# Attention softmax schedule rearranged across the scalar and vector engines, with the last modulation units reordered for the tensor engine

A Trainium2 kernel in raw Bass, reviewed for correctness before it was run.

## The reference

~~~python
import jax, jax.numpy as jnp
from jax import lax
import numpy as np
D_MODEL = 1024
BATCH = 1
SEQ = 256
DEPTH = 2
GRID_W = 64
CTX_LEN = 256
NA_HEADS = 8
NA_HEAD_DIM = 64
NA_WIDTH = NA_HEADS * NA_HEAD_DIM
NA_KR_MAX = 8
NA_KC = 16
SC_WIDTH = D_MODEL - NA_WIDTH
SC_CONV_W = 3
IN_WIDTH = 3 * NA_WIDTH + 3 * SC_WIDTH
CONF_CONV_W = 31
N_EXPERTS = 16
N_GROUPS = 4
EXPERTS_PER_GROUP = N_EXPERTS // N_GROUPS
TOP_K = 2
EXPERT_FF = 512
N_EVEN = (DEPTH + 1) // 2
N_ODD = DEPTH // 2
EPS = 1e-6
kernel_name = "hybrid_natten_shortconv_conformer_grouped_moe_dit"
def rms_norm(x, g):
    xf = x.astype(jnp.float32)
    y = xf * lax.rsqrt(jnp.mean(xf * xf, axis=-1, keepdims=True) + EPS)
    return (y * g.astype(jnp.float32)).astype(x.dtype)
def layer_norm(x, g, b):
    xf = x.astype(jnp.float32)
    mu = jnp.mean(xf, axis=-1, keepdims=True)
    var = jnp.mean(jnp.square(xf - mu), axis=-1, keepdims=True)
    y = (xf - mu) * lax.rsqrt(var + EPS) * g.astype(jnp.float32) + b.astype(jnp.float32)
    return y.astype(x.dtype)
def modulate(h, shift, scale):
    return h * (1 + scale) + shift
def depthwise_conv(x, w):
    k, ch = w.shape
    return lax.conv_general_dilated(
        x, w[:, None, :].astype(x.dtype), window_strides=(1,),
        padding=[((k - 1) // 2, k // 2)],
        dimension_numbers=("NWC", "WIO", "NWC"), feature_group_count=ch)
def split_heads(t):
    return t.reshape(t.shape[0], t.shape[1], NA_HEADS, NA_HEAD_DIM)
def neighbourhood_attention(q, k, v, k_ctx, v_ctx, rpb):
    b, s, h, dh = q.shape
    rows = s // GRID_W
    kr = min(NA_KR_MAX, rows)
    scale = dh ** -0.5
    qg = q.reshape(b, rows, GRID_W, h, dh)
    kg = k.reshape(b, rows, GRID_W, h, dh)
    vg = v.reshape(b, rows, GRID_W, h, dh)
    cols = np.arange(GRID_W)
    col_start = np.clip(cols - NA_KC // 2, 0, GRID_W - NA_KC)
    col_idx = col_start[:, None] + np.arange(NA_KC)[None, :]
    dc = col_idx - cols[:, None] + (NA_KC - 1)
    rpb_c = rpb.astype(jnp.float32)[:, :, dc]
    def row_block(r):
        rs = jnp.clip(r - kr // 2, 0, rows - kr)
        q_r = lax.dynamic_index_in_dim(qg, r, axis=1, keepdims=False)
        k_rows = lax.dynamic_slice_in_dim(kg, rs, kr, axis=1)
        v_rows = lax.dynamic_slice_in_dim(vg, rs, kr, axis=1)
        k_nb = k_rows[:, :, col_idx]
        v_nb = v_rows[:, :, col_idx]
        dr = rs + jnp.arange(kr) - r + (NA_KR_MAX - 1)
        bias = jnp.transpose(rpb_c[:, dr], (0, 2, 1, 3))
        s_loc = jnp.einsum("bwhd,brwkhd->bhwrk", q_r, k_nb).astype(jnp.float32) * scale + bias[None]
        s_loc = s_loc.reshape(b, h, GRID_W, kr * NA_KC)
        s_ctx = jnp.einsum("bwhd,blhd->bhwl", q_r, k_ctx).astype(jnp.float32) * scale
        p = jax.nn.softmax(jnp.concatenate([s_loc, s_ctx], axis=-1), axis=-1).astype(v.dtype)
        p_loc = p[..., :kr * NA_KC].reshape(b, h, GRID_W, kr, NA_KC)
        p_ctx = p[..., kr * NA_KC:]
        return (jnp.einsum("bhwrk,brwkhd->bwhd", p_loc, v_nb)
                + jnp.einsum("bhwl,blhd->bwhd", p_ctx, v_ctx))
    out = lax.map(row_block, jnp.arange(rows))
    return jnp.transpose(out, (1, 0, 2, 3, 4)).reshape(b, s, h * dh)
def context_attention(q, k, v):
    b, l, h, dh = q.shape
    s = jnp.einsum("blhd,bmhd->bhlm", q, k).astype(jnp.float32) * dh ** -0.5
    p = jax.nn.softmax(s, axis=-1).astype(v.dtype)
    return jnp.einsum("bhlm,bmhd->blhd", p, v).reshape(b, l, h * dh)
SPLITS = [NA_WIDTH, 2 * NA_WIDTH, 3 * NA_WIDTH, 3 * NA_WIDTH + SC_WIDTH, 3 * NA_WIDTH + 2 * SC_WIDTH]
def even_mixer(hx, hc, w_in, rpb, conv_w, w_out, ctx_live):
    q, k, v, gb, gc, hb = jnp.split(hx @ w_in, SPLITS, axis=-1)
    if ctx_live:
        qc, k_c, v_c, gbc, gcc, hbc = jnp.split(hc @ w_in, SPLITS, axis=-1)
    else:
        k_c, v_c = jnp.split(hc @ w_in[:, NA_WIDTH:3 * NA_WIDTH], 2, axis=-1)
    k_c, v_c = split_heads(k_c), split_heads(v_c)
    a_x = neighbourhood_attention(split_heads(q), split_heads(k), split_heads(v), k_c, v_c, rpb)
    b_x = gb * depthwise_conv(gc * hb, conv_w)
    y_x = jnp.concatenate([a_x, b_x], axis=-1) @ w_out
    if not ctx_live:
        return y_x, None
    a_c = context_attention(split_heads(qc), k_c, v_c)
    b_c = gbc * depthwise_conv(gcc * hbc, conv_w)
    y_c = jnp.concatenate([a_c, b_c], axis=-1) @ w_out
    return y_x, y_c
def conformer_conv(h, pw1_w, pw1_b, dw_w, dw_b, ln_g, ln_b, pw2_w, pw2_b):
    a, g = jnp.split(h @ pw1_w + pw1_b, 2, axis=-1)
    u = a * jax.nn.sigmoid(g)
    u = depthwise_conv(u, dw_w) + dw_b
    u = jax.nn.silu(layer_norm(u, ln_g, ln_b))
    return u @ pw2_w + pw2_b
def route(t, router_w, router_b):
    n = t.shape[0]
    scores = jax.nn.sigmoid((t @ router_w).astype(jnp.float32))
    sel = (scores + router_b.astype(jnp.float32)).reshape(n, N_GROUPS, EXPERTS_PER_GROUP)
    grp_score = jnp.sum(lax.top_k(sel, TOP_K)[0], axis=-1)
    g_star = jnp.argmax(grp_score, axis=-1)
    in_grp = jnp.take_along_axis(sel, g_star[:, None, None], axis=1)[:, 0]
    _, loc = lax.top_k(in_grp, TOP_K)
    idx = g_star[:, None] * EXPERTS_PER_GROUP + loc
    w = jnp.take_along_axis(scores, idx, axis=-1)
    w = w / jnp.sum(w, axis=-1, keepdims=True)
    return jnp.sum(jax.nn.one_hot(idx, N_EXPERTS, dtype=jnp.float32) * w[..., None], axis=1)
def moe_ffn(h, router_w, router_b, w1, w3, w2):
    shape = h.shape
    t = h.reshape(-1, shape[-1])
    gates = route(t, router_w, router_b).astype(t.dtype)
    out = jnp.zeros_like(t)
    for e in range(N_EXPERTS):
        y = (jax.nn.silu(t @ w1[e]) * (t @ w3[e])) @ w2[e]
        out = out + gates[:, e:e + 1] * y
    return out.reshape(shape)
def setup_inputs(seed: int = 0) -> dict:
    key = jax.random.key(seed)
    ks = iter(jax.random.split(key, 32))
    nrm = lambda shape, s: jax.random.normal(next(ks), shape, jnp.float32) * s
    d = D_MODEL
    return {
        "x": nrm((BATCH, SEQ, d), 1.0),
        "c": nrm((BATCH, d), 1.0),
        "ctx": nrm((BATCH, CTX_LEN, d), 1.0),
        "c_ctx": nrm((d,), 1.0),
        "norm1_g": 1.0 + nrm((DEPTH, d), 0.02),
        "norm2_g": 1.0 + nrm((DEPTH, d), 0.02),
        "w_mod": nrm((DEPTH, d, 6 * d), 0.5 * d ** -0.5),
        "b_mod": nrm((DEPTH, 6 * d), 0.02),
        "na_w_in": nrm((N_EVEN, d, IN_WIDTH), d ** -0.5),
        "na_rpb": nrm((N_EVEN, NA_HEADS, 2 * NA_KR_MAX - 1, 2 * NA_KC - 1), 0.02),
        "sc_conv_w": nrm((N_EVEN, SC_CONV_W, SC_WIDTH), SC_CONV_W ** -0.5),
        "ab_w_out": nrm((N_EVEN, d, d), d ** -0.5),
        "cf_pw1_w": nrm((N_ODD, d, 2 * d), d ** -0.5),
        "cf_pw1_b": nrm((N_ODD, 2 * d), 0.02),
        "cf_dw_w": nrm((N_ODD, CONF_CONV_W, d), CONF_CONV_W ** -0.5),
        "cf_dw_b": nrm((N_ODD, d), 0.02),
        "cf_ln_g": 1.0 + nrm((N_ODD, d), 0.02),
        "cf_ln_b": nrm((N_ODD, d), 0.02),
        "cf_pw2_w": nrm((N_ODD, d, d), d ** -0.5),
        "cf_pw2_b": nrm((N_ODD, d), 0.02),
        "router_w": nrm((d, N_EXPERTS), d ** -0.5),
        "router_b": nrm((N_EXPERTS,), 0.01),
        "moe_w1": nrm((DEPTH, N_EXPERTS, d, EXPERT_FF), d ** -0.5),
        "moe_w3": nrm((DEPTH, N_EXPERTS, d, EXPERT_FF), d ** -0.5),
        "moe_w2": nrm((DEPTH, N_EXPERTS, EXPERT_FF, d), EXPERT_FF ** -0.5),
        "final_g": 1.0 + nrm((d,), 0.02),
    }
def reference(x, c, ctx, c_ctx, norm1_g, norm2_g, w_mod, b_mod, na_w_in, na_rpb, sc_conv_w,
              ab_w_out, cf_pw1_w, cf_pw1_b, cf_dw_w, cf_dw_b, cf_ln_g, cf_ln_b, cf_pw2_w,
              cf_pw2_b, router_w, router_b, moe_w1, moe_w3, moe_w2, final_g):
    silu_c = jax.nn.silu(c)
    silu_cc = jax.nn.silu(c_ctx)
    cs = ctx
    for i in range(DEPTH):
        j = i // 2
        even = i % 2 == 0
        ctx_live = any(m % 2 == 0 for m in range(i + 1, DEPTH))
        mx = (silu_c @ w_mod[i] + b_mod[i])[:, None, :]
        sh1, sc1, g1, sh2, sc2, g2 = jnp.split(mx, 6, axis=-1)
        hx = modulate(rms_norm(x, norm1_g[i]), sh1, sc1)
        if even or ctx_live:
            mc = silu_cc @ w_mod[i] + b_mod[i]
            csh1, csc1, cg1, csh2, csc2, cg2 = jnp.split(mc, 6, axis=-1)
            hc = modulate(rms_norm(cs, norm1_g[i]), csh1, csc1)
        if even:
            y_x, y_c = even_mixer(hx, hc, na_w_in[j], na_rpb[j], sc_conv_w[j], ab_w_out[j], ctx_live)
        else:
            conf = (cf_pw1_w[j], cf_pw1_b[j], cf_dw_w[j], cf_dw_b[j], cf_ln_g[j], cf_ln_b[j],
                    cf_pw2_w[j], cf_pw2_b[j])
            y_x = conformer_conv(hx, *conf)
            y_c = conformer_conv(hc, *conf) if ctx_live else None
        x = x + g1 * y_x
        x = x + g2 * moe_ffn(modulate(rms_norm(x, norm2_g[i]), sh2, sc2),
                             router_w, router_b, moe_w1[i], moe_w3[i], moe_w2[i])
        if ctx_live:
            cs = cs + cg1 * y_c
            cs = cs + cg2 * moe_ffn(modulate(rms_norm(cs, norm2_g[i]), csh2, csc2),
                                    router_w, router_b, moe_w1[i], moe_w3[i], moe_w2[i])
    return rms_norm(x, final_g)
_drawn_inputs = setup_inputs
def setup_inputs(seed=0):
    import zlib
    import numpy as np
    out = dict(_drawn_inputs(seed))
    spreads = {}
    factors = {'na_rpb': 64.0,
     'cf_pw1_b': 5.407,
     'cf_ln_g': 16.992,
     'cf_ln_b': 7.218,
     'cf_pw2_b': 13.894,
     'final_g': 8.093}
    for name, (base, spread) in spreads.items():
        noise = np.random.default_rng([zlib.crc32(name.encode()), seed]).standard_normal(out[name].shape)
        drawn = base * np.exp(spread * noise) if base else spread * noise
        out[name] = __import__('jax').numpy.asarray(drawn.astype(out[name].dtype))
    for name, factor in factors.items():
        out[name] = (out[name] * factor).astype(out[name].dtype)
    return out
~~~

## The kernel before

This version passed the check below.

Parts that the change does not touch are left out, as marked.

~~~python
from contextlib import ExitStack
import concourse.bass as bass
from concourse import mybir
F32 = mybir.dt.float32
F32R = mybir.dt.float32r
I32 = mybir.dt.int32
ALU = mybir.AluOpType
ACT = mybir.ActivationFunctionType
AX = mybir.AxisListType
P = 128
D = 1024
KC = D // P
SEQ = 256
CTX = 256
NT = SEQ // P
HALF = 512
GRID_W = 64
ROWS = SEQ // GRID_W
HEADS = 8
DH = 64
NA = HEADS * DH
KR_MAX = 8
KCOL = 16
SC = D - NA
TAPS = 31
PAD = (TAPS - 1) // 2
EXPERTS = 16
GROUPS = 4
PER_GROUP = EXPERTS // GROUPS
FF = 512
FC = FF // P
TILES = GROUPS + 1
EPS = 1e-6
UNIT = 1024
RAW = 8
SPL = 6
BLOCK = 256
DENSE = 2
W_EXPERT = 12
W_GROUP = PER_GROUP * W_EXPERT
MOD_BLOCK = 768
MODS = 12
C_ID, C_TRI, C_ROW, C_SLOT, C_MASK, C_PRIO = 0, P, 2 * P, 2 * P + TILES * P, 2 * P + TILES * P + TILES, 0
C_PRIO = C_MASK + GRID_W
C_FLIP = C_PRIO + GROUPS
C_LOW = C_FLIP + P
C_OFF = C_LOW + PER_GROUP ** 2
C_N = C_OFF + PER_GROUP ** 2
R_C, R_CC, R_G, R_B, R_CONV, R_PW1, R_DWB, R_LNG, R_LNB = 0, 8, 16, 24, 40, 52, 68, 76, 84
R_N = 92
R_EARLY = R_CONV
PE_TAPS = 13
BA, BB, BC, BY, BT, BX = (0, 2), (1, 3), 3, 4, 6, 7
# ... lines 54 to 60 left out
def first_stream():
    out = []
    def mod(v):
        out.extend(("mod", v, k) for k in range(KC))
    def w(name, c0, width):
        for c in range(c0, c0 + width, BLOCK):
            out.extend(("w", name, c, h) for h in range(DENSE))
    def between(name_cols, mods_, per, ahead=True):
        m = [("mod", v, k) for v in mods_ for k in range(KC)]
        first = len(out)
        for name, c0, width in name_cols:
            w(name, c0, width)
        units = out[first:]
        del out[first:]
        for u in units:
            if not ahead:
                out.append(u)
                if u is units[0]:
                    continue
            out.extend(m[:per])
            del m[:per]
            if ahead:
                out.append(u)
        out.extend(m)
    mod(0)
    mod(1)
    between([("in", NA, NA), ("in", 2 * NA, NA)], (2, 3), 2, ahead=False)
    between([("in", 0, NA), ("in", 3 * NA + SC, SC), ("in", 3 * NA + 2 * SC, SC), ("in", 3 * NA, SC)], (4, 5), 1)
    between([("out", 0, D)], (6, 7, 8), 3)
    late = out[-2 * 3 - 2:]
    del out[-2 * 3 - 2:]
    out.extend(u for u in late if u[0] == "mod")
    out.extend(u for u in late if u[0] == "w")
    mod(9)
    last, pe = [("mod", 10, k) for k in range(KC)], [("mod", 11, k) for k in range(KC)]
    out.extend(pe[:4] + last[:2] + pe[4:] + last[2:])
    return out
def by_tensor(unit):
    return unit[0] == "mod" and unit[1] in (0, 1, 11)
def second_stream():
    out = []
    for c in range(0, D, BLOCK):
        out.extend(("w", "pw1", c, h) for h in range(DENSE))
        out.extend(("w", "pw1", D + c, h) for h in range(DENSE))
    for c in range(0, D, BLOCK):
        out.extend(("w", "pw2", c, h) for h in range(DENSE))
    return out
FIRST = first_stream()
SECOND = second_stream()
PE_UNITS = sum(by_tensor(u) for u in FIRST)
def done_count(u):
    return sum(not by_tensor(x) for x in FIRST[:u + 1]) + max(0, u + 1 - len(FIRST))
def tensor_count(u):
    return sum(by_tensor(x) for x in FIRST[:u + 1])
W_FIRST = sum(u[0] == "w" for u in FIRST)
TURN_UNITS = (W_GROUP, W_GROUP)
MOE_U = (len(FIRST), len(FIRST) + GROUPS * TURN_UNITS[0] + len(SECOND))
MOE_W = (W_FIRST, W_FIRST + GROUPS * W_GROUP + len(SECOND))
SECOND_U = len(FIRST) + GROUPS * TURN_UNITS[0]
SECOND_W = W_FIRST + GROUPS * W_GROUP
assert TURN_UNITS[0] % RAW == 0 and TURN_UNITS[1] % RAW == 0 and W_GROUP % SPL == 0
def turn_stream(layer):
    out = []
# ... lines 124 to 127 left out
TURN = (turn_stream(0), turn_stream(1))
PER = {
# ... lines 130 to 145 left out
SPILL_SEMS = ("w_rounded", "w_used", "unit_done", "silu_set", "hid_set", "hid_T", "hidT_rounded", "hidT_rest",
              "y_scaled", "y_rounded", "y_rest", "scattered", "x_added")
class Turn:
    def __init__(self, L, g, sems, spill=None, spill_raw=None):
        self.L, self.g, self.sems, self.spill, self.spill_raw = L, g, sems, spill, spill_raw
    def wait(self, eng, name, k):
        per, base = (f(self.L) for f in PER[name])
        if self.spill is None:
            eng.wait_ge(self.sems[name], self.g * per + (base + k))
        elif k <= 0:
            eng.wait_ge(self.sems[name], GROUPS * per + base + k)
        else:
# ... lines 158 to 171 left out
def program(nc, x, c, ctx, c_ctx, norm1_g, norm2_g, w_mod, b_mod, na_w_in, na_rpb, sc_conv_w, ab_w_out,
            cf_pw1_w, cf_pw1_b, cf_dw_w, cf_dw_b, cf_ln_g, cf_ln_b, cf_pw2_w, cf_pw2_b, router_w, router_b,
            moe_w1, moe_w3, moe_w2, final_g, consts, bias_scratch, out):
    with ExitStack() as stack:
        def sb(name, shape, dt=F32):
            return stack.enter_context(nc.sbuf_tensor(name, shape, dt))
        def sem(name):
            return stack.enter_context(nc.semaphore(name))
# ... lines 180 to 272 left out
        ps = stack.enter_context(nc.psum_tensor("ps", [P, 8, HALF], F32))
# ... lines 274 to 391 left out
        def _(eng):
            def free(u):
                if u >= RAW:
                    last = u - RAW
                    if last < len(FIRST) and by_tensor(FIRST[last]):
                        eng.wait_ge(tensor_unit, tensor_count(last))
                    else:
                        eng.wait_ge(unit_done, done_count(last))
            def load_dense(stream, u0):
                for i, unit in enumerate(stream):
# ... lines 402 to 457 left out
        def _(eng):
# ... lines 459 to 495 left out
            for h in range(HEADS):
# ... lines 497 to 500 left out
                if 1 <= h < HEADS - 1:
                    eng.wait_ge(scores, 2 * h)
                    load_bias(h + 1)
                if h == 1:
# ... lines 505 to 518 left out
        def _(eng):
            A = nc.scalar
# ... lines 521 to 607 left out
                A.mul(qT[:, n, :], ps[:, n % 4, 0:SEQ], float(DH) ** -0.5).then_inc(proj_taken, 1)
                if n == 1:
                    copy_mod(3)
                if n % 2 == 1:
                    round_upto(14 + n + 1)
            for n in range(4):
                tile_done(eng, 16 + n)
                A.copy(gcT[:, n, :], ps[:, n % 4, 0:SEQ]).then_inc(proj_taken, 1)
                if n % 2 == 1:
                    round_upto(18 + n + 1)
            copy_mod(4)
            round_upto(24)
            for n in range(4):
                eng.wait_ge(b_set, n + 1)
                A.copy(catHi[:, 4 + n, :], gated[:, n % 2, :]).then_inc(b_rounded, 1)
            for n in range(16 + 2):
                if n < 16:
                    eng.wait_ge(biased, n + 1)
                    if n >= 2:
                        eng.wait_ge(prob_T, n - 1)
                    A.activation(prob[:, n % 2, :], ps[:, 4 + n % 2, :], ACT.Exp, bias=smx[:, 0, n % 2:n % 2 + 1],
                                 accum_out=smx[:, 1, n % 2:n % 2 + 1]).then_inc(exped, 1)
                if n == 0:
                    copy_mod(5)
                if 1 <= n <= 16:
                    m = n - 1
                    eng.wait_ge(recips, m + 1)
                    A.activation(prob[:, m % 2, :], prob[:, m % 2, :], ACT.Copy, scale=smx[:, 2, m % 2:m % 2 + 1]).then_inc(normed, 1)
                    if n % 2 == 1 and n < 12:
                        round_upto(24 + n // 2 + 1)
                    if n == 8:
                        copy_cols(6)
                    if n == 14:
                        copy_cols(7)
                    eng.wait_ge(prob_T, m + 1)
                    if m >= 2:
                        eng.wait_ge(attended, m - 1)
                    A.copy(probT[:, m % 2], ps[:, m % 2, :].rearrange("p (k n) -> p k n", k=4)).then_inc(probT_set, 1)
                if n >= 2 and (n - 2) % 4 == 3:
                    hp = (n - 2) // 4
                    eng.wait_ge(attended, n - 1)
                    A.copy(catHi[:, hp, :], ps[:, 2 + hp % 2, 0:SEQ]).then_inc(a_rounded, 1)
            eng.dma_start(brow[:], b_mod[1:2, 5 * D:6 * D]).then_inc(brow_in, 16)
            round_upto(len(dense_units))
            copy_cols(8)
            copy_cols(9)
            def experts(L):
                eng.wait_ge(x_mixed, (L + 1) * 8)
                norm(2 + 2 * L, [xres[:, 0], xres[:, 1]], [htok[:, 0], htok[:, 1]])
                if L == 0:
                    eng.wait_ge(mod_copied, spread_count(5))
                A.copy(g2keep[:], mods[:, 5 * D:6 * D]).then_inc(g2_kept, 1)
# ... lines 660 to 693 left out
                def turn(tn):
                    looped = tn.spill is None
                    for pos, (kind, j) in enumerate(tn.stream()):
                        if j == 6 and looped:
                            y_round(tn)
                        for e in range(PER_GROUP):
                            if j == W13[e] + 4 + 5:
                                silu_of(tn, e)
                            if j == HID_T[e] + 6:
                                hidT_round(tn, e)
                        if L == 0 and looped:
                            for i in range(3):
                                if j == MOD_PE[i] + 6:
# ... lines 707 to 766 left out
            for ch in range(KC):
                if ch % 2 == 0:
                    eng.wait_ge(centred, 3 + ch // 2)
                A.activation(sT[:, ch, :], cT[:, ch, :], ACT.Silu, bias=cols[:, R_LNB + ch:R_LNB + ch + 1],
                             scale=cols[:, R_LNG + ch:R_LNG + ch + 1]).then_inc(s_act, 1)
                eng.wait_ge(s_act, ch + 1)
                A.copy(sThi[:, ch, :], sT[:, ch, :]).then_inc(s_rounded, 1)
# ... lines 774 to 778 left out
        def _(eng):
            V = nc.vector
# ... lines 781 to 785 left out
            def rest_dense(u, n):
                eng.wait_ge(w_rounded, n + 1)
                V.tensor_tensor(wlo[:, n % SPL, :], raw[:, u % RAW, :], whi[:, n % SPL, :], ALU.subtract).then_inc(unit_done, 1)
            def sum_mod(u, b, k):
                eng.wait_ge(raw_in[u % RAW], 16 * (u // RAW + 1))
# ... lines 791 to 798 left out
            def upto(k):
                while nw[0] < k:
# ... lines 801 to 804 left out
                    else:
                        sum_mod(u, unit[1], unit[2])
            def units(count):
                for _ in range(count):
                    if todo:
# ... lines 810 to 818 left out
            def inv_root(n, count):
                eng.wait_ge(root, n)
                link(V.reciprocal(stat[:, 0, 0:count], stat[:, 2, 0:count]))
            def fold_gain(scale, n):
                eng.wait_ge(gb_in, 16 * n)
                V.scalar_tensor_tensor(out=scale, in0=scale, scalar=1.0, in1=gB[:], op0=ALU.add, op1=ALU.mult).then_inc(g_folded, 1)
                eng.wait_ge(g_folded, n)
            def modulated(dst, src, i, gain, shift):
# ... lines 827 to 841 left out
            def early_remainder(k):
                for i in range(2):
                    eng.wait_ge(early_rounded, 2 * k + i + 1)
                    V.tensor_tensor(hTlo[:, i, k, :], xT[i][:, k, :], hThi[:, i, k, :], ALU.subtract).then_inc(early_rest, 1)
            for k in range(KC):
                for i in range(2):
# ... lines 848 to 856 left out
            for n in range(4):
                if n % 2 == 0:
                    upto(20 + n)
                tile_done(eng, 20 + n)
                eng.wait_ge(proj_taken, 16 + n + 1)
                V.tensor_tensor(ghp[:, n, 1:SEQ + 1], ps[:, n % 4, 0:SEQ], gcT[:, n, :], ALU.mult).then_inc(proj_vec, 1)
            for n in range(4):
                if n == 0:
                    upto(24)
                eng.wait_ge(proj_vec, n + 1)
                for tap in range(3):
                    w = cols[:, R_CONV + 4 * tap + n:R_CONV + 4 * tap + n + 1]
                    src = ghp[:, n, tap:tap + SEQ]
                    if tap == 0:
                        link(V.tensor_scalar(cvT[:, n, :], src, w, None, ALU.mult))
                    else:
                        link(V.scalar_tensor_tensor(out=cvT[:, n, :], in0=src, scalar=w, in1=cvT[:, n, :], op0=ALU.mult, op1=ALU.add))
            for n in range(4):
                tile_done(eng, 24 + n)
                if n >= 2:
                    eng.wait_ge(b_rounded, n - 1)
                V.tensor_tensor(gated[:, n % 2, :], ps[:, n % 4, 0:SEQ], cvT[:, n, :], ALU.mult).then_inc(b_set, 1)
                eng.wait_ge(b_rounded, n + 1)
                V.tensor_tensor(catLo[:, 4 + n, :], gated[:, n % 2, :], catHi[:, 4 + n, :], ALU.subtract).then_inc(proj_vec, 1)
            for n in range(16 + 1):
                if n < 16:
                    h, t = n // 2, n % 2
                    eng.wait_ge(scores, n + 1)
                    V.tensor_reduce(smx[:, 0, n % 2:n % 2 + 1], ps[:, 4 + n % 2, :], AX.X, ALU.max, negate=True).then_inc(biased, 1)
                if n >= 1:
                    m = n - 1
                    eng.wait_ge(exped, m + 1)
                    if m >= 2:
                        eng.wait_ge(normed, m - 1)
                    V.reciprocal(smx[:, 2, m % 2:m % 2 + 1], smx[:, 1, m % 2:m % 2 + 1]).then_inc(recips, 1)
                    if m % 4 == 3 and m >= 4:
                        hp = m // 4 - 1
                        eng.wait_ge(a_rounded, hp + 1)
                        V.tensor_tensor(catLo[:, hp, :], ps[:, 2 + hp % 2, 0:SEQ], catHi[:, hp, :], ALU.subtract).then_inc(a_rest, 1)
                if n < 12:
                    units(2)
                elif n < 16:
                    units((2, 2, 1, 1)[n - 12])
            eng.wait_ge(a_rounded, 4)
            V.tensor_tensor(catLo[:, 3, :], ps[:, 3, 0:SEQ], catHi[:, 3, :], ALU.subtract).then_inc(a_rest, 1)
            def mix(n, base, gate, tmp, extra=None):
                blk, t = n // 2, n % 2
                cols_ = slice(blk * BLOCK, (blk + 1) * BLOCK)
                tile_done(eng, base + n)
                src = ps[:, n % 4, 0:BLOCK]
                if extra is not None:
                    link(V.tensor_tensor(tmp[:, n % 2, :], src, extra[:, cols_], ALU.add))
                    src = tmp[:, n % 2, :]
                link(V.tensor_tensor(tmp[:, n % 2, :], src, gate[:, cols_], ALU.mult))
                V.tensor_tensor(xres[:, t, cols_], xres[:, t, cols_], tmp[:, n % 2, :], ALU.add).then_inc(x_mixed, 1)
            g1 = mods[:, 2 * D:3 * D]
            for n in range(8):
                if n == 2:
                    upto(32)
                mix(n, PROJ["out"], g1, ytmp)
                if 2 <= n < 6:
                    units(2)
            def experts(L):
                fold_gain(mods[:, 4 * D:5 * D], [1, 3][L])
                if L == 0:
                    units(3)
                mean_eps([6, 10][L], 2)
                inv_root([2, 5][L], 2)
                eng.wait_ge(x_mixed, 8 * (L + 1))
                for t in range(NT):
                    modulated(htok[:, t, :], xres[:, t, :], t, mods[:, 4 * D:5 * D], mods[:, 3 * D:4 * D])
                if L == 0:
                    units(5)
                (SCO, SEL, PAIR, GRP, EQ, W4, ONE, RANK, T1, GSEL, GATE, POS, RR, T2) = range(14)
                def r(i, n=EXPERTS):
                    return rt[:, i, :, 0:n]
                def grp(i):
                    return rt[:, i].rearrange("p t (g e) -> p t g e", e=PER_GROUP)
                def by_pair(tile):
                    return tile.rearrange("p n (i j) -> p n i j", i=PER_GROUP)
                sco = ps[:, BX, 0:NT * EXPERTS].rearrange("p (t n) -> p t n", t=NT)
                eng.wait_ge(route_pe, 5 * L + 2)
                eng.wait_ge(small_in, 32)
                link(V.tensor_tensor(r(SEL), sco, rb[:].unsqueeze(1).broadcast_to([P, NT, EXPERTS]), ALU.add))
                sel = rt[:, SEL].rearrange("p t (g e) -> p (t g) e", e=PER_GROUP)
                full = [P, NT * GROUPS, PER_GROUP, PER_GROUP]
                s_i = sel.unsqueeze(3).broadcast_to(full)
                s_j = sel.unsqueeze(2).broadcast_to(full)
                q0, q1 = pairs[:, 0], pairs[:, 1]
                wide = [P, NT * GROUPS, PER_GROUP ** 2]
                off = cst[:, C_OFF:C_OFF + PER_GROUP ** 2].unsqueeze(1).broadcast_to(wide)
                low = cst[:, C_LOW:C_LOW + PER_GROUP ** 2].unsqueeze(1).broadcast_to(wide)
                groups = rt[:, GRP, :, 0:GROUPS]
                link(V.tensor_tensor(by_pair(q0), s_i, s_j, ALU.add))
                V.tensor_tensor(by_pair(q1), s_j, s_i, ALU.is_ge).then_inc(vec, 1)
                own[0] += 1
                link(V.tensor_tensor(q0, q0, off, ALU.add))
                V.tensor_reduce(rt[:, RANK].rearrange("p t n -> p (t n)")[:, 0:NT * GROUPS], q0, AX.X, ALU.max).then_inc(vec, 1)
                own[0] += 1
                link(V.tensor_tensor(q1, q1, low, ALU.mult))
                link(V.tensor_tensor(by_pair(q0), s_j, s_i, ALU.is_gt))
                gsc = rt[:, RANK].rearrange("p t n -> p (t n)")[:, 0:NT * GROUPS].rearrange("p (t g) -> p t g", t=NT)
                link(V.tensor_reduce(r(EQ, 1), gsc, AX.X, ALU.max))
                link(V.tensor_tensor(r(W4, GROUPS), gsc, r(EQ, 1).broadcast_to([P, NT, GROUPS]), ALU.is_equal))
                prio = cst[:, C_PRIO:C_PRIO + GROUPS].unsqueeze(1).broadcast_to([P, NT, GROUPS])
                V.tensor_tensor(q0, q0, q1, ALU.max).then_inc(vec, 1)
                own[0] += 1
                link(V.tensor_tensor(r(W4, GROUPS), r(W4, GROUPS), prio, ALU.mult))
                link(V.tensor_reduce(r(EQ, 1), r(W4, GROUPS), AX.X, ALU.max))
                link(V.tensor_tensor(r(ONE, GROUPS), r(W4, GROUPS), r(EQ, 1).broadcast_to([P, NT, GROUPS]), ALU.is_equal))
                V.tensor_reduce(rt[:, T1].rearrange("p t (g e) -> p (t g) e", e=PER_GROUP), by_pair(q0), AX.X, ALU.add) \
                 .then_inc(routed, 1)
                eng.wait_ge(routed, 2 * L + 1)
# ... lines 970 to 972 left out
                link(V.tensor_tensor(r(T1), r(GSEL), sco, ALU.mult))
                link(V.tensor_reduce(r(T2, 1), r(T1), AX.X, ALU.add))
                link(V.reciprocal(r(EQ, 1), r(T2, 1)))
                V.tensor_tensor(r(GATE), r(T1), r(EQ, 1).broadcast_to([P, NT, EXPERTS]), ALU.mult).then_inc(routed, 1)
                eng.wait_ge(routed, 2 * L + 2)
                eng.wait_ge(route_pe, 5 * L + 3)
                cnt = ps[:, BC, 64:64 + 3 * GROUPS]
                link(V.tensor_tensor(r(T1, GROUPS), cnt[:, 0:2 * GROUPS].rearrange("p (t g) -> p t g", t=NT), r(ONE, GROUPS), ALU.mult))
                link(V.tensor_reduce(r(POS, 1), r(T1, GROUPS), AX.X, ALU.add))
                link(V.tensor_tensor(r(T1, GROUPS), r(ONE, GROUPS), prio, ALU.mult))
                link(V.tensor_reduce(r(T2, 1), r(T1, GROUPS), AX.X, ALU.add))
                link(V.tensor_scalar(r(T2, 1), r(T2, 1), -float(P), float(P * GROUPS), ALU.mult, ALU.add))
                link(V.tensor_scalar(r(W4, 1), r(POS, 1), P - 0.5, None, ALU.is_gt))
# ... lines 986 to 994 left out
                link(V.tensor_scalar(rt[:, RR, 0, 0:GROUPS], cnt[:, 2 * GROUPS:3 * GROUPS], P + 0.5, None, ALU.is_gt))
                link(V.tensor_reduce(rt[:, RR, 1, 0:1], rt[:, RR, 0, 0:GROUPS], AX.X, ALU.add))
                link(V.tensor_tensor(rt[:, RR, 0, 4:8], rt[:, RR, 0, 0:GROUPS], cst[:, C_PRIO:C_PRIO + GROUPS], ALU.mult))
                link(V.tensor_reduce(rt[:, RR, 1, 1:2], rt[:, RR, 0, 4:8], AX.X, ALU.add))
                link(V.tensor_scalar(rt[:, RR, 1, 2:3], rt[:, RR, 1, 0:1], float(GROUPS), None, ALU.mult))
                link(V.tensor_tensor(rt[:, RR, 1, 1:2], rt[:, RR, 1, 2:3], rt[:, RR, 1, 1:2], ALU.subtract))
                V.tensor_copy(flag[:], rt[:, RR, 1, 0:2]).then_inc(flag_set, 1)
                V.memset(spread[:].bitcast(F32), 0.0).then_inc(y_clear, 1)
# ... lines 1003 to 1005 left out
                if L == 0:
                    units(len(todo))
                eng.wait_ge(y_clear, 2 * L + 2)
                for a in range(2):
                    eng.wait_ge(xg_rounded, 10 * L + a + 1)
                    V.tensor_tensor(xglo[:, 4 * a:4 * a + 4, :], ps[:, a, :].rearrange("p (k n) -> p k n", k=4),
                                    xghi[:, 4 * a:4 * a + 4, :], ALU.subtract).then_inc(xg_rest, 1)
                eng.wait_ge(route_act, 3 * L + 3)
                link(V.tensor_reduce(gspill[:], gslot[:, GROUPS, :].rearrange("p (g e) -> p e g", e=PER_GROUP), AX.X, ALU.add))
                def rest_turn(tn, pos, j):
                    n = MOE_W[L] + j
                    tn.wait(eng, "w_rounded", j + 1)
                    V.tensor_tensor(wlo[:, n % SPL, :], raw[:, (MOE_U[L] + pos) % RAW, :], whi[:, n % SPL, :],
                                    ALU.subtract).then_inc(tn.sem("unit_done"), 1)
                def mod_diag(g, s):
                    if s == 0:
# ... lines 1022 to 1032 left out
                def y_remainder(tn):
                    tn.wait(eng, "y_rounded", 1)
                    V.tensor_tensor(ylo[:], yg[:], yhi[:], ALU.subtract).then_inc(tn.sem("y_rest"), 1)
                def x_add(tn, i):
                    t, half = i // 2, i % 2
# ... lines 1038 to 1079 left out
                with eng.Fori(0, GROUPS) as g:
                    turn(Turn(L, g, sems))
                    for a in range(2):
                        eng.wait_ge(xg_rounded, g * 2 + (10 * L + 3 + a))
                        V.tensor_tensor(xglo[:, 4 * a:4 * a + 4, :], ps[:, a, :].rearrange("p (k n) -> p k n", k=4),
                                        xghi[:, 4 * a:4 * a + 4, :], ALU.subtract).then_inc(xg_rest, 1)
                own[0] += GROUPS
                last = Turn(L, GROUPS, sems)
# ... lines 1088 to 1120 left out
            for t in range(NT):
                for a in range(2):
# ... lines 1123 to 1125 left out
                    lo = fTlo[:, 4 * a:4 * a + 4, t * P:(t + 1) * P]
                    V.tensor_tensor(lo, ps[:, 2 * t + a, :].rearrange("p (k n) -> p k n", k=4), hi, ALU.subtract).then_inc(hT_rest, 1)
            link(V.memset(uT[:, :, 0:PAD], 0.0))
            link(V.memset(uT[:, :, PAD + SEQ:], 0.0))
# ... lines 1130 to 1163 left out
            link(V.tensor_scalar(mB[:], ps[:, BT, 0:SEQ], 1.0 / D, None, ALU.mult))
            V.tensor_tensor(cT[:], cT[:], mB[:].unsqueeze(1).broadcast_to([P, KC, SEQ]), ALU.subtract).then_inc(centred, 1)
            eng.wait_ge(centred, 1)
            eng.wait_ge(ln_sum, 2)
# ... lines 1168 to 1173 left out
            for ch in range(KC):
                eng.wait_ge(s_rounded, ch + 1)
                V.tensor_tensor(sTlo[:, ch, :], sT[:, ch, :], sThi[:, ch, :], ALU.subtract).then_inc(s_rest, 1)
            eng.wait_ge(pw2b_in, 16)
            for n in range(8):
# ... lines 1179 to 1189 left out
        def _(eng):
            T = nc.tensor
            def three(dst, lhi, llo, rhi, rlo, first, last):
                T.matmul(dst, lhi, rhi, start=first, stop=False)
                T.matmul(dst, llo, rhi, start=False, stop=False)
                return T.matmul(dst, lhi, rlo, start=False, stop=last)
            def spread_mod(b):
# ... lines 1197 to 1202 left out
                for i in range(2):
                    T.matmul(ps[:, 6 + i, :], ones[:], acc[:, b % 2, i * HALF:(i + 1) * HALF], start=True, stop=True).then_inc(mod_spread, 1)
            def spread_cols(b):
                eng.wait_ge(mod_copied, spread_count(max(b - 2, 5)))
                last_u = max(u for u, unit in enumerate(FIRST) if unit[0] == "mod" and unit[1] == b)
                eng.wait_ge(unit_done, done_count(last_u))
# ... lines 1209 to 1266 left out
            def weights_left(n0, width_tok, acts, bank, m, done):
# ... lines 1268 to 1274 left out
                return ins
            def finish(ins, last):
                ins.then_inc(w_used if last else proj, 1)
                nproj[0] += 1
            def xc(k, part):
# ... lines 1280 to 1337 left out
            def score(n):
                h, t = n // 2, n % 2
                lo = (h % 2) * DH
                if n >= 2:
                    eng.wait_ge(exped, n - 1)
                T.matmul(ps[:, 4 + n % 2, :], qT[lo:lo + DH, h // 2, t * P:(t + 1) * P], kT[lo:lo + DH, h // 2, :],
                         start=True, stop=False)
                eng.wait_ge(bias_masked, h + 1)
                T.matmul(ps[:, 4 + n % 2, 0:SEQ], cst[:, C_FLIP:C_FLIP + P], bias[:, h % 2, t, :],
                         start=False, stop=True).then_inc(scores, 1)
            eng.wait_ge(proj_taken, 16)
            score(0)
# ... lines 1350 to 1352 left out
            for n in range(16 + 1):
                if n + 2 < 16:
                    score(n + 2)
                if n < 16:
                    eng.wait_ge(normed, n + 1)
                    if n >= 2:
                        eng.wait_ge(probT_set, n - 1)
                    for q in range(4):
                        ins = T.transpose(ps[:, n % 2, q * P:(q + 1) * P], prob[:, n % 2, q * P:(q + 1) * P], ident)
                    ins.then_inc(prob_T, 1)
                if n == 6:
# ... lines 1364 to 1366 left out
                if n:
                    m = n - 1
                    h, t = m // 2, m % 2
                    eng.wait_ge(probT_set, m + 1)
                    hp, lo = h // 2, (h % 2) * DH
                    if m % 4 == 0 and hp >= 2:
                        eng.wait_ge(a_rest, hp - 1)
                    for q in range(4):
                        ins = T.matmul(ps[lo:lo + DH, 2 + hp % 2, t * P:(t + 1) * P], vv[:, q, h * DH:(h + 1) * DH],
                                       probT[:, m % 2, q, :], start=(q == 0), stop=(q == 3))
                    ins.then_inc(attended, 1)
            eng.wait_ge(a_rest, 4)
            def after_mix(base, x0):
                def free(n):
                    if n - base >= 4:
                        eng.wait_ge(x_mixed, x0 + n - base - 3)
                return free
            for i in range(4):
                block_right(lambda k, part, t: (catHi, catLo)[part][:, k, t * P:(t + 1) * P], range(NT), four,
                            after_mix(PROJ["out"], 0))
                if i == 0:
                    spread_cols(8)
            spread_cols(9)
            last_units = [u for u, unit in enumerate(FIRST) if unit[0] == "mod" and unit[1] == MODS - 1]
            def last_block(count):
                for _ in range(count):
                    u = last_units.pop(0)
                    k = FIRST[u][2]
                    if k == 0:
                        eng.wait_ge(brow_in, 16)
                        for i in range(2):
                            T.matmul(ps[0:1, BY + i, :], ones[0:1, 0:1], brow[0:1, i * HALF:(i + 1) * HALF], start=True, stop=False)
                    eng.wait_ge(raw_in[u % RAW], 16 * (u // RAW + 1))
                    for i in range(2):
                        ins = T.matmul(ps[0:1, BY + i, :], pair[:, k, 0:1], raw[:, u % RAW, i * HALF:(i + 1) * HALF],
                                       start=False, stop=(k == KC - 1))
                    ins.then_inc(tensor_unit, 1)
            last_block(4)
            def experts(L):
                for t in range(NT):
                    eng.wait_ge(h_set, 4 * L + t + 1)
                    for a in range(2):
                        for k in range(4):
                            ins = T.transpose(ps[:, 2 * t + a, k * P:(k + 1) * P],
                                              htok[:, t, (4 * a + k) * P:(4 * a + k + 1) * P], ident)
                        ins.then_inc(h_T, 1)
                eng.wait_ge(small_in, 32)
                eng.wait_ge(mod_copied, spread_count(9))
                eng.wait_ge(hT_rounded, 8 * L + 4)
                for k in range(KC):
                    ins = T.matmul(ps[0:EXPERTS, BX, P:P + SEQ], rw[:, k, :], hTr[:, k, :], start=(k == 0), stop=(k == KC - 1))
                ins.then_inc(route_pe, 1)
                eng.wait_ge(route_act, 3 * L + 1)
                for t in range(NT):
                    ins = T.transpose(ps[:, BX, t * EXPERTS:(t + 1) * EXPERTS], scoT[:, t * P:(t + 1) * P],
                                      cst[0:EXPERTS, C_ID:C_ID + EXPERTS])
                ins.then_inc(route_pe, 1)
                if L == 0:
                    last_block(4)
                eng.wait_ge(routed, 2 * L + 1)
                one = lambda t: rt[:, 6, t, 0:GROUPS]
                tri = cst[:, C_TRI:C_TRI + P]
                T.matmul(ps[:, BC, 64:68], tri, one(0), start=True, stop=True)
                T.matmul(ps[:, BC, 68:72], tri, one(1), start=True, stop=False)
                T.matmul(ps[:, BC, 68:72], ones[:], one(0), start=False, stop=True)
                T.matmul(ps[:, BC, 72:76], ones[:], one(0), start=True, stop=False)
                T.matmul(ps[:, BC, 72:76], ones[:], one(1), start=False, stop=True).then_inc(route_pe, 1)
                def gather(tile):
                    for k in range(KC):
                        dst = ps[:, k // 4, (k % 4) * P:(k % 4 + 1) * P]
                        for t in range(NT):
                            sel = pick[:, t, bass.ds(tile * P, P)] if not isinstance(tile, int) else pick[:, t, tile * P:(tile + 1) * P]
                            ins = T.matmul(dst, htok[:, t, k * P:(k + 1) * P], sel, start=(t == 0), stop=(t == NT - 1))
                    ins.then_inc(gathered, 1)
                if L == 0:
                    spread_cols(10)
                eng.wait_ge(pick_set, 2 * L + 2)
                gather(0)
                eng.wait_ge(flag_set, L + 1)
                eng.wait_ge(mod_copied, spread_count(10))
                for t in range(NT):
                    ins = T.matmul(ps[:, BT, t * P:(t + 1) * P], ones[:], diag[:, t, :], start=True, stop=True)
                ins.then_inc(route_pe, 1)
                eng.wait_ge(routed, 2 * L + 2)
# ... lines 1451 to 1461 left out
                def scatter(tn, i):
                    t, half = i // 2, i % 2
                    if i == 0:
                        tn.wait(eng, "y_rest", 1)
                        if L == 0 and tn.spill is None:
                            eng.wait_ge(mod_copied, tn.g * 4 + SPREADS)
                    elif XBANK[i] == XBANK[i - 1]:
                        tn.wait(eng, "x_added", i)
                    dst = ps[:, XBANK[i], :]
                    T.matmul(dst, spread[:, t * P:(t + 1) * P], yhi[:, half * HALF:(half + 1) * HALF], start=True, stop=False)
                    T.matmul(dst, spread[:, t * P:(t + 1) * P], ylo[:, half * HALF:(half + 1) * HALF], start=False, stop=True) \
                     .then_inc(tn.sem("scattered"), 1)
                def transpose_hidden(tn, e):
# ... lines 1475 to 1478 left out
                def mod_piece(tn, s, i):
                    g = tn.g
                    if i == 0:
                        eng.wait_ge(mod_diag_set, g * 2 + (s + 1))
                        if s == 0:
                            tn.wait(eng, "x_added", 4)
                    if not (s == 0 and i == 0):
                        eng.wait_ge(mod_copied, g * 4 + (SPREADS + 2 * s + i))
                    w = MOD_BLOCK // 2
                    T.matmul(ps[:, BX, 0:w], ones[:], acc[:, s, i * w:(i + 1) * w], start=True, stop=True).then_inc(mod_spread, 1)
                order_ = expert_order()
                def turn(tn):
                    looped = tn.spill is None
                    for pos, (kind, j) in enumerate(tn.stream()):
# ... lines 1493 to 1499 left out
                        for ee in range(PER_GROUP):
                            if j == HID_T[ee]:
                                transpose_hidden(tn, ee)
                                if looped and ee == PER_GROUP - 1:
                                    gather(tn.g + 1)
                        if L == 0 and looped:
# ... lines 1506 to 1613 left out
HID_T = [12, 20, 32, 44]
SCATTER = [4, 8, 12, 16]
XBANK = [BX] * 4
MOD_PE = [24, 28, 40, 44]
MOD_DVE = [20, 36]
def spread_count(b):
    return 2 * (b - 1) if b < 6 else 8 + b - 5
SPREADS = spread_count(MODS - 1)
ACC_USES = (5, 4)
PROJ = {"out": 28, "pw1": 36, "pw2": 36 + 16}
# ... lines 1624 to 1635 left out
TILE_END = tile_ends()
_INS = ["x", "c", "ctx", "c_ctx", "norm1_g", "norm2_g", "w_mod", "b_mod", "na_w_in", "na_rpb", "sc_conv_w", "ab_w_out",
        "cf_pw1_w", "cf_pw1_b", "cf_dw_w", "cf_dw_b", "cf_ln_g", "cf_ln_b", "cf_pw2_w", "cf_pw2_b", "router_w",
        "router_b", "moe_w1", "moe_w3", "moe_w2", "final_g"]
def shape_constants():
# ... lines 1641 to 1649 left out
    k[:, C_MASK:C_MASK + GRID_W] = np.tile(np.where(inside, 0.0, -1e30)[::-1], (2, 1))
# ... lines 1651 to 1656 left out
def kernel(**inputs):
# ... lines 1658 to 1662 left out
    for name in _INS:
        a = np.ascontiguousarray(inputs[name])
        arrays[f"in_{name}"] = a
        args.append(nc.dram_tensor(f"in_{name}", a.shape, mybir.dt.from_np(a.dtype), kind="ExternalInput").ap())
    arrays["in_consts"] = shape_constants()
    args.append(nc.dram_tensor("in_consts", [P, C_N], F32, kind="ExternalInput").ap())
    args.append(nc.dram_tensor("bias_scratch", [HEADS * 7, P], F32, kind="Internal").ap())
    args.append(nc.dram_tensor("out_0", [1, SEQ, D], F32, kind="ExternalOutput").ap())
# ... lines 1671 to 1674 left out
~~~

## The change

The change shortens the softmax chain in the attention loop. The scalar engine normalises row block n in the same trip as its Exp, and the vector engine computes the reciprocal in the same trip as the maximum, with one weight unit placed on each side of the reciprocal. The low halves of the finished head pairs are taken inside the vector loop and after it. The tensor engine also takes six units of the last modulation block before the experts instead of four, and the vector unit counts are shifted to match.

~~~diff
--- before.py
+++ after.py
@@ -92,9 +92,9 @@
     out.extend(u for u in late if u[0] == "mod")
     out.extend(u for u in late if u[0] == "w")
     mod(9)
     last, pe = [("mod", 10, k) for k in range(KC)], [("mod", 11, k) for k in range(KC)]
-    out.extend(pe[:4] + last[:2] + pe[4:] + last[2:])
+    out.extend(pe[:6] + last[:2] + pe[6:] + last[2:])
     return out
 def by_tensor(unit):
     return unit[0] == "mod" and unit[1] in (0, 1, 11)
 def second_stream():
@@ -628,12 +628,13 @@
                     A.activation(prob[:, n % 2, :], ps[:, 4 + n % 2, :], ACT.Exp, bias=smx[:, 0, n % 2:n % 2 + 1],
                                  accum_out=smx[:, 1, n % 2:n % 2 + 1]).then_inc(exped, 1)
                 if n == 0:
                     copy_mod(5)
+                if n < 16:
+                    eng.wait_ge(recips, n + 1)
+                    A.activation(prob[:, n % 2, :], prob[:, n % 2, :], ACT.Copy, scale=smx[:, 2, n % 2:n % 2 + 1]).then_inc(normed, 1)
                 if 1 <= n <= 16:
                     m = n - 1
-                    eng.wait_ge(recips, m + 1)
-                    A.activation(prob[:, m % 2, :], prob[:, m % 2, :], ACT.Copy, scale=smx[:, 2, m % 2:m % 2 + 1]).then_inc(normed, 1)
                     if n % 2 == 1 and n < 12:
                         round_upto(24 + n // 2 + 1)
                     if n == 8:
                         copy_cols(6)
@@ -877,27 +878,24 @@
                     eng.wait_ge(b_rounded, n - 1)
                 V.tensor_tensor(gated[:, n % 2, :], ps[:, n % 4, 0:SEQ], cvT[:, n, :], ALU.mult).then_inc(b_set, 1)
                 eng.wait_ge(b_rounded, n + 1)
                 V.tensor_tensor(catLo[:, 4 + n, :], gated[:, n % 2, :], catHi[:, 4 + n, :], ALU.subtract).then_inc(proj_vec, 1)
-            for n in range(16 + 1):
-                if n < 16:
-                    h, t = n // 2, n % 2
-                    eng.wait_ge(scores, n + 1)
-                    V.tensor_reduce(smx[:, 0, n % 2:n % 2 + 1], ps[:, 4 + n % 2, :], AX.X, ALU.max, negate=True).then_inc(biased, 1)
-                if n >= 1:
-                    m = n - 1
-                    eng.wait_ge(exped, m + 1)
-                    if m >= 2:
-                        eng.wait_ge(normed, m - 1)
-                    V.reciprocal(smx[:, 2, m % 2:m % 2 + 1], smx[:, 1, m % 2:m % 2 + 1]).then_inc(recips, 1)
-                    if m % 4 == 3 and m >= 4:
-                        hp = m // 4 - 1
-                        eng.wait_ge(a_rounded, hp + 1)
-                        V.tensor_tensor(catLo[:, hp, :], ps[:, 2 + hp % 2, 0:SEQ], catHi[:, hp, :], ALU.subtract).then_inc(a_rest, 1)
-                if n < 12:
-                    units(2)
-                elif n < 16:
-                    units((2, 2, 1, 1)[n - 12])
+            for n in range(16):
+                eng.wait_ge(scores, n + 1)
+                if n >= 2:
+                    eng.wait_ge(normed, n - 1)
+                V.tensor_reduce(smx[:, 0, n % 2:n % 2 + 1], ps[:, 4 + n % 2, :], AX.X, ALU.max, negate=True).then_inc(biased, 1)
+                units(1)
+                eng.wait_ge(exped, n + 1)
+                V.reciprocal(smx[:, 2, n % 2:n % 2 + 1], smx[:, 1, n % 2:n % 2 + 1]).then_inc(recips, 1)
+                if n < 14:
+                    units(1)
+                if n % 4 == 2 and n > 2:
+                    hp = n // 4 - 1
+                    eng.wait_ge(a_rounded, hp + 1)
+                    V.tensor_tensor(catLo[:, hp, :], ps[:, 2 + hp % 2, 0:SEQ], catHi[:, hp, :], ALU.subtract).then_inc(a_rest, 1)
+            eng.wait_ge(a_rounded, 3)
+            V.tensor_tensor(catLo[:, 2, :], ps[:, 2, 0:SEQ], catHi[:, 2, :], ALU.subtract).then_inc(a_rest, 1)
             eng.wait_ge(a_rounded, 4)
             V.tensor_tensor(catLo[:, 3, :], ps[:, 3, 0:SEQ], catHi[:, 3, :], ALU.subtract).then_inc(a_rest, 1)
             def mix(n, base, gate, tmp, extra=None):
                 blk, t = n // 2, n % 2
@@ -918,16 +916,16 @@
                     units(2)
             def experts(L):
                 fold_gain(mods[:, 4 * D:5 * D], [1, 3][L])
                 if L == 0:
-                    units(3)
+                    units(2)
                 mean_eps([6, 10][L], 2)
                 inv_root([2, 5][L], 2)
                 eng.wait_ge(x_mixed, 8 * (L + 1))
                 for t in range(NT):
                     modulated(htok[:, t, :], xres[:, t, :], t, mods[:, 4 * D:5 * D], mods[:, 3 * D:4 * D])
                 if L == 0:
-                    units(5)
+                    units(6)
                 (SCO, SEL, PAIR, GRP, EQ, W4, ONE, RANK, T1, GSEL, GATE, POS, RR, T2) = range(14)
                 def r(i, n=EXPERTS):
                     return rt[:, i, :, 0:n]
                 def grp(i):
@@ -1400,9 +1398,9 @@
                     for i in range(2):
                         ins = T.matmul(ps[0:1, BY + i, :], pair[:, k, 0:1], raw[:, u % RAW, i * HALF:(i + 1) * HALF],
                                        start=False, stop=(k == KC - 1))
                     ins.then_inc(tensor_unit, 1)
-            last_block(4)
+            last_block(6)
             def experts(L):
                 for t in range(NT):
                     eng.wait_ge(h_set, 4 * L + t + 1)
                     for a in range(2):
@@ -1421,9 +1419,9 @@
                     ins = T.transpose(ps[:, BX, t * EXPERTS:(t + 1) * EXPERTS], scoT[:, t * P:(t + 1) * P],
                                       cst[0:EXPERTS, C_ID:C_ID + EXPERTS])
                 ins.then_inc(route_pe, 1)
                 if L == 0:
-                    last_block(4)
+                    last_block(2)
                 eng.wait_ge(routed, 2 * L + 1)
                 one = lambda t: rt[:, 6, t, 0:GROUPS]
                 tri = cst[:, C_TRI:C_TRI + P]
                 T.matmul(ps[:, BC, 64:68], tri, one(0), start=True, stop=True)
~~~

## The check

The check is the build for the chip, then a run in the instruction-level simulator with its race detector on. The run must end, and the outputs must be finite and agree with the reference within bounds. The ways it can end:

A. it passes
B. a data race: two accesses to the same memory (SBUF, PSUM or DRAM) that nothing orders, a PSUM bank conflict among them
C. a semaphore race: a wait that different increments can meet, or an increment or clear that is not ordered with a wait and can change what the wait sees
D. deadlock or hang: instructions wait on each other for ever, whether the build finds the cycle, the simulator stops, or the run times out
E. NaN or inf turns up in an output or on the way
F. wrong values: finite, but they differ from the reference by more than the check allows
G. a read of memory that was never written or still holds another tile's data, or an access out of bounds
H. the build refuses the kernel: no space, an operand or instruction that the hardware rules do not allow, or a check of the builder such as low-precision accumulation
I. the chip stops the program with an error

## The review, before the run

**Softmax buffers.** DVE writes `smx[:, 0, n % 2]` after `eng.wait_ge(normed, n - 1)`, so Exp n-2 and normalise n-2 are over. `smx[:, 1]` is rewritten by Exp n only after ACT has waited for recips n in the trip before. `smx[:, 2]` is covered by the same normed wait. `prob[:, n % 2]` is rewritten after `prob_T >= n - 1`. The normalise reads Exp's output after exped n+1, then recips n+1, so that chain is ordered. Safe.

**Deadlock through the units.** After `upto(24)` the list runs mod, mod, mod, w, six times, then six mods. Trip n takes units 2n and 2n+1. The w units have indices 3, 7, 11, 15, 19 and 23, so each is the second unit of trip 1, 3, 5, 7, 9 or 11. Each therefore comes after `.then_inc(recips, 1)`. ACT rounds the same unit in that trip, after its recips wait, so neither engine holds the other. The total is 14*2 + 2 = 30, as before.

**Column spreads.** Mod 6 ends at index 9 (trip 4), and the spread visible at PE trip 6 comes later. Mod 7 ends at index 20, the first unit of trip 10. The body of the later spread is not shown, but no cycle appears.

**Last modulation block.** The stream is now pe 0-5, last 0-1, pe 6-7, last 2-7. Six plus two PE units and two plus six DVE units match it. Loading last 2-5 reuses the slots of pe 2-5, which the first `last_block(6)` frees. Last 6-7 reuse the slots of last 0-1, freed by `units(2)`. `free`, `done_count` and `tensor_count` are computed from FIRST. Safe.

**Head-pair remainders, a_rounded and a_rest.** ACT rounds a head pair at n = 5, 9, 13 and 17, so a_rounded reaches 4 with hp 0, 1, 2, 3. In the old DVE loop m = 7, 11, 15 gave hp 0, 1, 2, and hp 3 followed the loop. That made four a_rest increments, and `eng.wait_ge(a_rest, 4)` on PE meant that everything was ready.

In the new loop, `if n % 4 == 2 and n > 2` holds at n = 6, 10 and 14. With `hp = n // 4 - 1` these are hp 0, 1 and 2. The added lines after the loop then do `catLo[:, 2, :]` again and increment a_rest again. Head pair 3 follows. The count is 3 + 1 + 1 = 5.

The fourth increment is thus the repeated head pair 2. It waits only for `a_rounded, 3`, which ACT gave in trip 13. It can arrive before PE has finished m = 15. After its own last attended matmul, PE passes `eng.wait_ge(a_rest, 4)` at once and enters `block_right`.

There it reads `(catHi, catLo)[part][:, k, ...]` for every k, including k = 3. ACT writes `catHi[:, 3, :]` only after attended 16, and DVE writes `catLo[:, 3, :]` after a_rounded 4. No visible wait puts either write before the PE read. The first output block needs only the first two out weights, finished early in the loop, so weight waits would not order it either. `after_mix` waits only from the fifth tile.

PSUM has the same hole. ACT and DVE still read `ps[:, 3, 0:SEQ]` for head pair 3, while the fourth output tile should use bank 3 (mix reads `n % 4`) with no x_mixed wait. The values may come out right if PE reaches k = 3 late, but the accesses are unordered, which a race detector reports. If PE is early it would read stale or unwritten bytes.

The earlier uses of a_rest hold: m = 8 needs 1 (DVE trip 6) and m = 12 needs 2 (trip 10). All increments come from DVE in order, so this is a wrong count and not a semaphore race.

**Shapes, numerics and build.** No operand, dtype or shape is new. Repeating the head pair 2 subtraction gives the same values.

The place that deserves the least trust is the pair of remainder blocks around the end of the DVE attention loop.

Chances: A 3%, B 87%, C 1%, D 2%, E 2%, F 2%, G 2%, H 1%, I 0%.

Forecast: B

## The result

The version failed with a data race.

~~~text
RaceCondition: Single-core race (core 0)
WRITE(catHi_68) without proper synchronization with prior op READ(catHi_68) which is PE instruction #957, but this WRITE is only synchronized with PE instructions through #946.
Prior Instruction I-6449 :  PE Matmult out=[dt.float32@ps_set:[[4096, 128], [1, 256]]] in=[dt.float32r@wlo_set+768:[[6144, 128], [1, 256]], dt.float32r@catHi_68_set+768:[[2048, 128], [1, 128]]] start_tensor_calc=False stop_tensor_calc=False tile_size=(128, 128) tile_position=(0, 0) 
Current Instruction I-1852 : ACT TensorCopy wait:S[attended]>=16 out=[dt.float32r@catHi_68_set+768:[[2048, 128], [1, 256]]] in=[dt.float32@ps_set+1536:[[4096, 128], [1, 256]]]  update:S[a_rounded]++1
~~~

## The repair

A later version passed the same check. Against the failing version:

~~~diff
--- before.py
+++ after.py
@@ -887,20 +887,18 @@
                 units(1)
                 eng.wait_ge(exped, n + 1)
                 V.reciprocal(smx[:, 2, n % 2:n % 2 + 1], smx[:, 1, n % 2:n % 2 + 1]).then_inc(recips, 1)
                 if n < 14:
                     units(1)
                 if n % 4 == 2 and n > 2:
                     hp = n // 4 - 1
                     eng.wait_ge(a_rounded, hp + 1)
                     V.tensor_tensor(catLo[:, hp, :], ps[:, 2 + hp % 2, 0:SEQ], catHi[:, hp, :], ALU.subtract).then_inc(a_rest, 1)
-            eng.wait_ge(a_rounded, 3)
-            V.tensor_tensor(catLo[:, 2, :], ps[:, 2, 0:SEQ], catHi[:, 2, :], ALU.subtract).then_inc(a_rest, 1)
             eng.wait_ge(a_rounded, 4)
             V.tensor_tensor(catLo[:, 3, :], ps[:, 3, 0:SEQ], catHi[:, 3, :], ALU.subtract).then_inc(a_rest, 1)
             def mix(n, base, gate, tmp, extra=None):
                 blk, t = n // 2, n % 2
                 cols_ = slice(blk * BLOCK, (blk + 1) * BLOCK)
                 tile_done(eng, base + n)
                 src = ps[:, n % 4, 0:BLOCK]
                 if extra is not None:
                     link(V.tensor_tensor(tmp[:, n % 2, :], src, extra[:, cols_], ALU.add))
~~~

## Why

The fault is a miscount on `a_rest`. The tensor engine passes `eng.wait_ge(a_rest, 4)` and enters the output projection, trusting the fourth increment to mean that head pair 3 is finished.

Before the change this held. The vector loop fired at m = 7, 11 and 15, which gave head pairs 0, 1 and 2, and the lines after the loop gave head pair 3. The fourth increment was head pair 3, and it came after `eng.wait_ge(a_rounded, 4)`.

In the new loop, `if n % 4 == 2 and n > 2` holds at n = 6, 10 and 14. With `hp = n // 4 - 1` these are again head pairs 0, 1 and 2. The two lines added after the loop then repeat head pair 2, ending in `.then_inc(a_rest, 1)`. The order is now 0, 1, 2, 2, 3: five increments, and the fourth is the repeat.

The repeat waits only for `eng.wait_ge(a_rounded, 3)`, a value already awaited at n = 14. The vector engine therefore reaches it straight after the last reciprocal. That reciprocal precedes the rest of the last row block's chain: the scalar engine's normalise, the transposes, the copy to `probT`, and the matmuls that bring `attended` to 16. Nothing in that chain has to finish before the fourth increment.

So once the tensor engine has issued its last `attended` matmul, nothing in the code shown makes it wait for the scalar engine's copy before it starts the first output tiles. `block_right` reads every k of `catHi` and `catLo`.

The message agrees. The scalar TensorCopy waits for `S[attended]>=16`, reads `ps_set+1536` (3 * 512, bank 3) and writes `catHi_68_set+768` (3 * 256, head pair 3). The matmul reads `catHi_68_set+768` with count 128, which is k = 3 and t = 0. It writes from column 0 of `ps`, bank 0, using slot 0 of `wlo`; this fits the first output tile. The copy waits on `attended`, which covers the tensor engine only "through #946", while the read is #957.

The repair deletes the two lines of the repeat. Increments become 0, 1, 2, 3. The fourth now comes only after `a_rounded` 4, hence after the `catHi[:, 3, :]` copy, and it is attached to the instruction that writes `catLo[:, 3, :]`. Both vector and scalar reads of bank 3 are covered as well. This is a cure: it restores the ordering, and the data is unchanged because the deleted subtraction recomputed the same values. The deleted wait protected nothing else.

The rest of the change stays in the version that passed: the earlier normalise, the moved unit counts, the reordered last modulation block, and `last_block(6)` with `last_block(2)`. None of it causes this failure. The waits for `a_rest` 1 and 2 inside the attention loop were met correctly in both versions.

The tool stopped at one pair of accesses. By the code, the `catLo[:, 3, :]` write and the bank 3 reads were left unordered too, but no run shows them reported. How far wrong the outputs would have been is also not shown.

## On a chip

Yes, it could do harm: the tensor engine could read chunk 3 of `catHi` and `catLo` before it is written and give wrong values, and a later tile in bank 3 could collide with the scalar or vector read of it. This rests on the code's semaphore counts and, for the collision, on the Trainium skill's "PSUM — Partial Sum Buffer", which says two engines in one bank and quadrant at once raise an error and corrupt data. How often the timing would expose it on a chip is not run.

## The review in hindsight

The review named the fault, the place and the letter. The deciding step was listing which head pair each `a_rest` increment stands for: 6, 10 and 14 give 0, 1 and 2, then the post-loop lines "do `catLo[:, 2, :]` again", so "The count is 3 + 1 + 1 = 5" against a wait for 4. It then asked what the fourth increment waits for, found only `a_rounded, 3`, and followed the tensor engine to k = 3 of the first output block. The reported accesses are the `catHi` pair among those it named.

It also checked that no weight wait or `after_mix` wait would order the read by accident, which is what turned a miscount into a race. It said the increment "can arrive before PE has finished m = 15". The code supports something stronger: nothing on the vector engine stands between the last reciprocal and the repeat, while that row block still has normalise, transpose, copy and matmul ahead of it.

## What to carry to other kernels

When a loop is shifted by a trip, list for both versions which work item each semaphore increment stands for, both inside the loop and in the lines that drain it. A drain step that the old trip count needed may already be done inside the new loop, and an extra increment ahead of the last item can satisfy a downstream wait one item early. Here the repeat wrote the same values before the output projection could read them, so the harm lay in the increment attached to it; elsewhere a repeated write must itself be checked against its readers.
